# A change to a kernel

A Trainium2 kernel in raw Bass. Each change is traced through the code before it is run; then its result is given, and at the end why.

## The inputs

From the reference program:

~~~python
D_MODEL = 1024
BATCH = 1
SEQ = 512
DEPTH = 2
NORM_EPS = 1e-6
N_BUCKETS = 32
MAX_DISTANCE = 128
N_ATTN_HEADS = 8
SSM_HEADS = 8
SSM_HEAD_DIM = 64
SSM_D_INNER = SSM_HEADS * SSM_HEAD_DIM
SSM_GROUPS = 2
SSM_STATE = 128
SSM_CONV = 4
SSM_CHUNK = 128
SSM_CONV_CH = SSM_D_INNER + 2 * SSM_GROUPS * SSM_STATE
DSA_HEADS = N_ATTN_HEADS
DSA_HEAD_DIM = 64
IDX_HEADS = 4
IDX_DIM = 64
DSA_TOPK = 256
DSA_Q_BLOCK = 128
EVEN_SPLITS = (SSM_D_INNER, SSM_CONV_CH, SSM_HEADS, DSA_HEADS * DSA_HEAD_DIM, DSA_HEAD_DIM, DSA_HEAD_DIM, IDX_HEADS * IDX_DIM, IDX_DIM, IDX_HEADS)
EVEN_COLS = sum(EVEN_SPLITS)
EVEN_MIX = SSM_D_INNER + DSA_HEADS * DSA_HEAD_DIM
NSA_HEADS = N_ATTN_HEADS
NSA_KV_GROUPS = 2
NSA_HEAD_DIM = 128
NSA_KV_DIM = NSA_KV_GROUPS * NSA_HEAD_DIM
CMP_BLOCK = 32
CMP_STRIDE = 16
SEL_BLOCK = 64
SEL_TOPN = 16
WINDOW = 512
NSA_Q_BLOCK = 32
ODD_SPLITS = (NSA_HEADS * NSA_HEAD_DIM,) + (NSA_KV_DIM,) * 6 + (3 * NSA_HEADS,)
ODD_COLS = sum(ODD_SPLITS)
~~~

The reference program's inputs, by name, type and shape:

~~~text
x: float32 [1, 512, 1024]
rel_bias: float32 [32, 8]
attn_norm: float32 [2, 1024]
ffn_norm: float32 [2, 1024]
even_w_in: float32 [1, 1024, 2508]
even_conv_w: float32 [1, 4, 1024]
even_conv_b: float32 [1, 1024]
even_dt_bias: float32 [1, 8]
even_a_log: float32 [1, 8]
even_d_skip: float32 [1, 8]
even_ssm_norm: float32 [1, 512]
even_q_norm: float32 [1, 64]
even_k_norm: float32 [1, 64]
even_w_out: float32 [1, 1024, 1024]
odd_w_in: float32 [1, 1024, 2584]
odd_q_norm: float32 [1, 128]
odd_kc_norm: float32 [1, 128]
odd_ks_norm: float32 [1, 128]
odd_kw_norm: float32 [1, 128]
odd_cmp_pos_k: float32 [1, 32, 128]
odd_cmp_pos_v: float32 [1, 32, 128]
odd_cmp_k_w1: float32 [1, 4096, 128]
odd_cmp_k_w2: float32 [1, 128, 128]
odd_cmp_v_w1: float32 [1, 4096, 128]
odd_cmp_v_w2: float32 [1, 128, 128]
odd_w_out: float32 [1, 1024, 1024]
moe_router_group: float32 [2, 1024, 4]
moe_router_expert: float32 [2, 4, 1024, 8]
moe_w_gate: float32 [2, 32, 1024, 512]
moe_w_up: float32 [2, 32, 1024, 512]
moe_w_down: float32 [2, 32, 512, 1024]
~~~

## The kernel

This version passes the check below. Parts that the changes do not touch are left out, as marked.

~~~python
from contextlib import ExitStack, contextmanager
import numpy as np
import concourse.bass as bass
from concourse import mybir
F32 = mybir.dt.float32
BF16 = mybir.dt.bfloat16
I32 = mybir.dt.int32
ALU = mybir.AluOpType
ACT = mybir.ActivationFunctionType
AX = mybir.AxisListType
P = 128
SEQ, DM = 512, 1024
NT = SEQ // P
KD = DM // P
EPS = 1e-6
NEG = -1e30
CLAMP = 1e20
TAKEN = -3e38
NB, HEADS = 32, 8
# ... lines 20 to 38 left out
OG, OD = 2, 128
# ... lines 40 to 47 left out
MG, EPG = 4, 8
NE = MG * EPG
# ... lines 50 to 55 stand in the diff
NR = MG + NE
FH = FF // 2
EW = 2 * KD * FF + (FF // P) * DM
RING = 3
TRIPS = NE // RING
MORE = SEQ // CAP - 1
O_RING = 0
O_X = RING * EW
O_HT = O_X + NT * DM
O_ROWS = O_HT + KD * SEQ
# ... lines 66 to 76 left out
def wait_apart(eng, *waits):
    waits = [(sem, value if isinstance(value, int) else eng.to_reg(value)) for sem, value in waits]
    if not isinstance(waits[0][1], int):
        eng.wait_ge(waits[0][0], 1)
    for sem, value in waits:
        eng.wait_ge(sem, value)
class Chain:
    def __init__(self, eng, sem):
        self.eng, self.sem, self.n, self.term = eng, sem, 0, None
# ... lines 86 to 92 left out
    def loose(self, ins):
        self.n += 1
        ins.then_inc(self.sem, 1)
    def enter(self, i, per_trip):
        self.term, self.start, self.per = i * per_trip, self.n, per_trip
    def leave(self, trips):
        assert self.n - self.start == self.per, (self.n - self.start, self.per)
        self.n, self.term = self.start + trips * self.per, None
# ... lines 101 to 114 left out
def past(name):
    return COUNTS_ON[name][1] if name in COUNTS_ON else 0
# ... lines 117 to 119 left out
    def sb(self, name, shape, dt=F32):
        return self.ctx.enter_context(self.nc.sbuf_tensor(name, shape, dt))
# ... lines 122 to 126 left out
def bcast_rows(ap, n, parts=P):
    return bass.AP(ap.tensor, ap.offset, [[0, parts], [1, n]])
def split(ap, *dims):
    names = "abcd"[:len(dims)]
    return ap.rearrange(f"p ({' '.join(names)}) -> p {' '.join(names)}", **dict(zip(names, dims)))
def build(nc, ins, out):
    ctx = ExitStack()
    with ctx:
        ctx.enter_context(nc.allow_non_contiguous_dma(reason="small parameters, channels onto partitions"))
        env = Env(nc, ctx)
        sb, S = env.sb, env.s
        dram = lambda name, shape: nc.dram_tensor(name, shape, F32, kind="Internal").ap()
        arena = sb("arena", [P, ARENA])
        bank = [ctx.enter_context(nc.psum_tensor(f"bank{n}", [P, 512], F32)) for n in range(8)]
        def at(off, *dims):
            n = int(np.prod(dims))
            return split(arena[:, off:off + n], *dims) if len(dims) > 1 else arena[:, off:off + n]
        bias_row_d = dram("bias_row_d", [HEADS, BIAS_W])
        y_d = [dram(f"y_d{n}", [2 * NA, 512]) for n in range(2)]
        ident = sb("ident", [P, P])
# ... lines 147 to 151 left out
        score_base = sb("score_base", [P, SEQ])
        minus1 = sb("minus1", [P, 3])
        nhalf = sb("nhalf", [P, 36])
# ... lines 155 to 167 stand in the diff
        NORM = {"n0": 0, "m0n": 1, "n2": 2, "m1n": 3}
        TURN = {"n0": 0, "eo": 1, "m0n": 2, "n2": 3, "oo": 4, "m1n": 5}
        def rows_ready(eng, tag, tiles):
            eng.wait_ge(S("norm_row"), NT * NORM[tag] + tiles)
        def norm_act(act, tag, x_ready):
            for i in range(NT):
                x_ready(act, i)
                nc.scalar.activation(rows[:, i, :], xt[:, i, :], ACT.Square,
                                     accum_out=ss[:, i:i + 1]).then_inc(S("norm_sq"), 1)
# ... lines 177 to 184 left out
        def norm_row(dve, tag, i):
            dve.wait_ge(S("norm_rstd"), NT * NORM[tag] + i + 1)
            dve.wait_ge(S("gain_in"), 16 * (NORM[tag] + 1))
            nc.vector.scalar_tensor_tensor(rows[:, i, :], xt[:, i, :], rstd[:, i:i + 1], gain[:], ALU.mult,
                                           ALU.mult).then_inc(S("norm_row"), 1)
# ... lines 190 to 192 left out
        def turn_pe(pe, tag, src, ready, then=None):
            for i in range(NT + 1):
                if i == NT:
                    if then:
                        then(i - 1)
                    break
                ready(pe, i)
                for half in range(2):
                    if i >= 2:
                        pe.wait_ge(S(f"turn_out{half}"), NT * TURN[tag] + i - 1)
                    for k in range(4):
                        mm = nc.tensor.transpose(bank[(2 * i + half) % 4][:, k * P:(k + 1) * P],
                                                 src(i, 4 * half + k), ident[:])
                    mm.then_inc(S("turned"), 1)
                if then and i >= 1:
                    then(i - 1)
        def turn_evac(eng, tag, dst, i, half):
            eng.wait_ge(S("turned"), 2 * NT * TURN[tag] + 2 * i + half + 1)
            d = dst[:, 4 * half:4 * half + 4, i * P:(i + 1) * P]
            b = split(bank[(2 * i + half) % 4][:, :], 4, P)
            ins_ = nc.vector.tensor_copy(d, b) if half else nc.scalar.activation(d, b, ACT.Copy)
            ins_.then_inc(S(f"turn_out{half}"), 1)
# ... lines 215 to 221 left out
        class Attention:
# ... lines 223 to 346 left out
            def pool(self, pool):
                with pool.Fori(0, self.trips) as it:
                    for s in range(STAGES):
                        for i in range(NT):
# ... lines 351 to 378 stand in the diff
        xtok = at(e0, NT, DI)
# ... lines 380 to 395 left out
        O_EW = e0
# ... lines 397 to 404 left out
        krn = at(O_EW + 3328, NT, P)
        junk = at(O_ROWS + NT * DI, NT, DI)
# ... lines 407 to 416 stand in the diff
        conv_w = sb("conv_w", [P, TAPS, CT])
# ... lines 418 to 442 left out
        def even_sp(sp):
# ... lines 444 to 467 left out
            sp.wait_ge(S("ep_mm"), J_Q)
# ... lines 469 to 474 stand in the diff
            sp.dma_start(T, src).then_inc(S(done), 16)
        def even_pe(pe):
# ... lines 477 to 609 left out
# ... lines 610 to 616 stand in the diff
                turn_evac(act, "n0", hT, i, 0)
            for half in range(2):
                act.wait_ge(S("bias_mm"), half + 1)
                nc.scalar.activation(brow[0:HEADS, half * 512:(half + 1) * 512], bank[4 + half][0:HEADS, :],
                                     ACT.Copy).then_inc(S("brow"), 1)
# ... lines 622 to 680 left out
            for i in range(NT):
# ... lines 682 to 691 left out
                for g in range(SG):
                    nc.scalar.activation(yjunk[:, g * 256:(g + 1) * 256], y_t[:, g * 256:(g + 1) * 256], ACT.Square,
                                         accum_out=ssg[:, g:g + 1]).then_inc(S("y_sq"), 1)
# ... lines 695 to 708 left out
# ... lines 709 to 714 stand in the diff
                nonlocal steps
                steps += 1
                ins_.then_inc(S("pool_const"), 1)
            g_ = nc.gpsimd
            c(g_.memset(ident[:], 0.0)); c(g_.memset(ones[:], 1.0)); c(g_.memset(onesb[:], 1.0)); c(g_.memset(tri[:], 1.0))
# ... lines 720 to 728 stand in the diff
            c(g_.affine_select(out=ident[:], in_=ident[:], compare_op=ALU.not_equal, fill=1.0, base=0,
                               pattern=[[-1, P]], channel_multiplier=1))
# ... lines 731 to 734 left out
            c(g_.affine_select(out=score_base[:, SEQ - P:], in_=score_base[:, SEQ - P:], compare_op=ALU.is_ge, fill=NEG,
                               base=0, pattern=[[-1, P]], channel_multiplier=1))
# ... lines 737 to 775 left out
        def even_dve(dve, link):
# ... lines 777 to 825 left out
            for i in range(NT):
# ... lines 827 to 876 left out
                for g in range(SG):
                    cs = slice(g * 256, (g + 1) * 256)
                    ins_ = v_.scalar_tensor_tensor(rows_m[:, 0, i, cs], y_t[:, cs], ssg[:, g:g + 1], ssm_gain[:, cs],
# ... lines 880 to 891 left out
# ... lines 892 to 898 stand in the diff
# ... lines 899 to 903 left out
        def flat(ap):
            return ap.rearrange("p a b -> p (a b)")
        def even_weigh(a, pool, it, s, m, i):
            return nc.gpsimd.tensor_tensor(a.coef[:, m % 4, :], a.sums[:, m % 4, :], minus1[:, 0:2], ALU.pow)
        def even_finish(a, dve, link, it, s, m, i):
# ... lines 909 to 917 left out
        even_att = Attention("ea", even_branches, loop_pairs, HEADS // 4,
                             [at(RING * EW - SEQ, SEQ), at(O_XBCS, SEQ)],
# ... lines 920 to 926 stand in the diff
# ... lines 927 to 936 left out
        O_OW = 2 * EW
# ... lines 938 to 944 left out
        o_wo = [hT, ow[0]]
        o_mixT = at(O_OW + KD * 512, KD, SEQ)
# ... lines 947 to 980 left out
        def odd_pe(pe):
# ... lines 982 to 1047 left out
            pe.wait_ge(S("oq_out"), past("oq_out") + 2 * NT)
# ... lines 1049 to 1055 stand in the diff
                turn_evac(act, "n2", hT, i, 0)
            def ev(n, dst, src):
                act.wait_ge(S("op_mm"), past("op_mm") + n + 1)
                nc.scalar.activation(dst, src, ACT.Copy).then_inc(S("op_ev"), 1)
# ... lines 1060 to 1090 left out
            for half in range(2):
                for i in range(NT):
                    n = NT * half + i
                    act.wait_ge(S("oq_turned"), past("oq_turned") + n + 1)
                    nc.scalar.activation(oqT[:, 4 * half:4 * half + 4, i * P:(i + 1) * P], split(bank[2 + n % 2][:, :], 4, P),
                                         ACT.Copy, scale=qk_gain[:, 0:1]).then_inc(S("oq_out"), 1)
# ... lines 1097 to 1099 left out
            act.wait_ge(S("oss"), past("oss") + 3 * NT)
# ... lines 1101 to 1106 stand in the diff
            pool.wait_ge(S("opar_in"), past("opar_in") + 16 * 8)
            g_.tensor_scalar(qk_gain[:, 0:1], qk_gain[:, 0:1], OD ** -0.5, None, ALU.mult).then_inc(S("qscale"), 1)
# ... lines 1109 to 1123 left out
        def odd_dve(dve, link):
# ... lines 1125 to 1170 left out
            v_.tensor_tensor(kc_rows, kc_rows, kc_ss[:].unsqueeze(2).broadcast_to((NC, OG, OD)), ALU.mult).then_inc(S("kc_n"), 1)
            query_squares(1)
            scale_queries(1)
            dve.wait_ge(S("T_in1"), past("T_in1") + 16)
# ... lines 1175 to 1181 stand in the diff
            per = HPG // STAGES
# ... lines 1183 to 1217 left out
        odd_att = Attention("oa", [[o_compressed(i), o_branch(i, 0), o_branch(i, 1)] for i in range(NT)],
                            loop_heads, HEADS // STAGES,
                            [at(O_CT + n * SEQ, SEQ) for n in range(STAGES)],
                            [at(O_KROWS + n * TW, TW) for n in range(STAGES)],
# ... lines 1222 to 1239 stand in the diff
        xeT = at(m0, 4, P); m0 += 512
        hidT = at(m0, 2, P); m0 += 256
# ... lines 1242 to 1252 stand in the diff
        oh_g = at(r0, NT, MG); r0 += NT * MG
        es = at(r0, NT, EPG); r0 += NT * EPG
        oh_e = at(r0, 2, NT, EPG); r0 += 2 * NT * EPG
# ... lines 1256 to 1262 stand in the diff
        xrow = at(r0, NE); r0 += NE
# ... lines 1264 to 1267 left out
        pos = at(r0, 2 * NT); r0 += 2 * NT
        base = at(r0, 2 * NT); r0 += 2 * NT
        xbase = at(r0, 2 * NT); r0 += 2 * NT
        over = at(r0, 2 * NT); r0 += 2 * NT
        onesr = at(r0, NE); r0 += NE
        is_slot = at(r0, 2 * NT, 2, CAP); r0 += 2 * NT * P
        named = at(r0, 2 * NT, NE); r0 += 2 * NT * NE
        row_f = at(r0, NE); r0 += NE
# ... lines 1276 to 1301 stand in the diff
                    for h in range(2):
# ... lines 1303 to 1336 left out
        def rows_of_slots(dve, link, out_, src, f, missing, ready):
            dve.wait_ge(*ready)
# ... lines 1339 to 1366 stand in the diff
            pick_rows().then_inc(S(f"{t}_picked"), 1)
        def rows_out(act, t, c):
            act.wait_ge(S(f"{t}_picked"), c + 2)
            act.wait_ge(S(f"{t}_xturn"), c + 1)
            copy_picked().then_inc(S(f"{t}_rows"), 1)
# ... lines 1372 to 1402 left out
            nc.vector.tensor_tensor(hid, act_g, bank[1][:, FH:2 * FH], ALU.mult).then_inc(S(f"{t}_hid"), 1)
# ... lines 1404 to 1420 stand in the diff
            eng.wait_ge(S(f"{t}_yfree"), NE * (L + 1) + RING)
        def further(eng, t, layer, body, first=None, last=None, none=None):
            eng.wait_ge(S("m_routed"), past("m_routed") + layer + 1)
# ... lines 1424 to 1443 left out
        def moe_sp(sp, L, mixed, prev_norm, att):
# ... lines 1445 to 1448 left out
            for g in range(MG):
                sp.dma_start(router_w[L][:, :, MG + g * EPG:MG + (g + 1) * EPG],
                             ins["moe_router_expert"][L, g].rearrange("(k p) e -> p k e", p=P)).then_inc(S(f"{t}_rw"), 16)
            att.done(sp)
# ... lines 1453 to 1461 stand in the diff
                sp.wait_ge(S(f"{t}_dn"), c + 2 + L * NE)
                down_weights(sp, t, L, c + RING, u)
            with sp.Fori(0, TRIPS - 1) as it:
                for u in range(RING):
                    next_weights(it * RING + u, u)
            for u in range(NE - RING * TRIPS):
                next_weights(RING * (TRIPS - 1) + u, u)
            if L == 0:
                odd_early(sp)
            def body(j):
                sp.wait_ge(S(f"{x}_step"), j * X_STEPS + 1)
                e = sp.value_load(more_i[0:1, bass.ds(j + 1, 1)], min_val=0, max_val=NE - 1)
                weights(sp, x, L, e, 0)
# ... lines 1475 to 1478 left out
        def moe_pe(pe, L):
            t, x = "m", f"mx{L}"
            pe.sem_inc(S(f"{x}_step"), 1)
            if L == 0:
                pe.sem_inc(S(f"{t}_dn"), 1)
# ... lines 1484 to 1500 stand in the diff
                    mm = nc.tensor.matmul(bank[5][:, i * NE:(i + 1) * NE], (tri_strict if j == i else onesb)[:], oh_sum[:, j, :],
# ... lines 1502 to 1504 left out
            mm.then_inc(S(f"{t}_cnt"), 1)
            pe.wait_ge(S(f"{t}_hi"), NT * (L + 1))
            pe.wait_ge(S(f"{t}_mid"), NT * (L + 1))
            pe.wait_ge(S(f"{t}_lo"), NT * (L + 1))
# ... lines 1509 to 1519 stand in the diff
                    x_turn(pe, t, c + 1)
# ... lines 1521 to 1526 stand in the diff
                x_step(pe, x, j, X_ONES)
# ... lines 1528 to 1536 left out
                gate_up_mms(0).then_inc(S(f"{x}_step"), 1)
                x_step(pe, x, j, X_HID)
                turn_hidden().then_inc(S(f"{x}_step"), 1)
                x_step(pe, x, j, X_HT)
# ... lines 1541 to 1564 stand in the diff
            nc.scalar.activation(small[:, 8, :], small[:, 8, :], ACT.Exp).then_inc(S(f"{t}_exp"), 1)
            rows_out(act, t, L * NE)
            x_out(act, t, L * NE)
            rows_out(act, t, L * NE + 1)
            def body(e, c, cu, u, after):
                silu(act, t, c)
                if after >= 1:
                    x_out(act, t, c + 1)
                if after >= 2:
                    rows_out(act, t, c + 2)
                y_out(act, t, c, u)
            per_expert(act, L, body)
            def more(j):
                x_step(act, x, j, X_SLOTS)
                copy_picked().then_inc(S(f"{x}_step"), 1)
                x_step(act, x, j, X_TURN)
                copy_x().then_inc(S(f"{x}_step"), 1)
                x_step(act, x, j, X_GU)
                nc.scalar.activation(act_g, bank[1][:, 0:FH], ACT.Silu).then_inc(S(f"{x}_step"), 1)
                x_step(act, x, j, X_DN)
                nc.scalar.activation(yb[:, 0, :], bank[3][:, :], ACT.Copy).then_inc(S(f"{x}_step"), 1)
            further(act, t, L, more, last=lambda n: wait_apart(act, (S(f"{x}_step"), n * X_STEPS + 1)),
                    none=lambda: fence(act, t, L))
            for i in range(NT):
                act.dma_start(y_rows[:, :, i, :], y_d[L].rearrange("(t k h) c -> t k (h c)", k=2, h=2)[i * P:(i + 1) * P]).then_inc(S(f"{t}_yin{i}"), 16)
# ... lines 1590 to 1600 stand in the diff
                scatter_y(t, L, e % RING, e)
# ... lines 1602 to 1610 left out
        def moe_dve(dve, L, link):
            t, x = "m", f"mx{L}"
            v_ = nc.vector
# ... lines 1614 to 1624 stand in the diff
                return ap.unsqueeze(2).broadcast_to((P, NT, n))
# ... lines 1626 to 1640 left out
            v_.tensor_tensor(small[:, 8, :], small[:, 6, :], small[:, 5, :], ALU.subtract).then_inc(S(f"{t}_d"), 1)
            for k in range(2):
                ins_ = v_.tensor_tensor(oh[:, k].rearrange("p i (g e) -> p i g e", g=MG), oh_g.unsqueeze(3).broadcast_to((P, NT, MG, EPG)),
# ... lines 1644 to 1649 stand in the diff
            link(v_.tensor_scalar(small[:, 9, :], small[:, 8, :], 1.0, None, ALU.add))
# ... lines 1651 to 1686 stand in the diff
                          (S(f"{t}_slots"), L + 1)).then_inc(S(f"{t}_slot_rows"), 1)
# ... lines 1688 to 1691 left out
            link(v_.tensor_scalar(more_i[:], more_f, float(NE - 1), None, ALU.min))
# ... lines 1693 to 1710 stand in the diff
                more_link.leave(NX)
                x_step(dve, x, j, X_G)
                nc.vector.tensor_tensor(hid, act_g, bank[1][:, FH:2 * FH], ALU.mult).then_inc(S(f"{x}_step"), 1)
# ... lines 1714 to 1743 left out
# ... lines 1744 to 1752 stand in the diff
# ... lines 1753 to 1781 left out
~~~

## The check

Each version is built for the chip and then run in the instruction-level simulator with its race detector on. The run must end, and the outputs must be finite and agree with the reference within bounds. A version can fail by a data race, a semaphore race, a deadlock, NaN or inf, wrong values, a read of memory that it has not written, or a refusal by the build. The simulator fills memory that was never written with NaN and refuses most reads of bytes that still belong to an earlier tile. The race detector takes semaphore waits and drains, with what follows from them, as order. Queue order serves between TensorE's matmuls and transposes, except in the row-tile case below; on another engine it does not order a compute instruction's write after an earlier compute instruction's read, whatever the distance. It also counts as data races, when nothing orders them, two engines on one PSUM bank and 32-partition quadrant, reads included; two matmuls from different row tiles of one tiling mode into one bank and quadrant; and two Pool instructions in which different Q7 cores both read or both write the same 16 partitions, the cores being counted from each operand's start partition. A wait on an engine's compute instruction covers its earlier compute instructions. Most reads of SBUF or PSUM bytes last written under another tensor's name are refused, padding included.

## Change 1, to the kernel above

~~~diff
--- before.py
+++ after.py
@@ -50,6 +50,7 @@
 FF = 512
 NA = 2 * SEQ
 CAP = 64
+AWAY = 1000
 NX = (NA - 1) // (CAP + 1)
 NBLK = NE + NX
 ROWS = NBLK * CAP
@@ -155,13 +156,24 @@
         iota32 = sb("iota32", [P, NE])
         row_off = sb("row_off", [P, NE])
         more_at = sb("more_at", [P, MORE])
-        first_rows = sb("first_rows", [P, CAP])
+        slots = sb("slots", [P, CAP])
         y_row = sb("y_row", [P, 2, NT])
         half_row = sb("half_row", [P, 1])
         slot_row = sb("slot_row", [P, NE + 1], I32)
         gain = sb("gain", [P, DM])
         ss = sb("ss", [P, NT])
         rstd = sb("rstd", [P, NT])
+        def half_of(ap):
+            return ap.bitcast(BF16)
+        HB = DM // 2
+        spare = [at(O_HT + n * HB, HB) for n in range(8)]
+        parts = [[half_of(spare[n]) for n in range(4)],
+                 [half_of(spare[4 + n]) for n in range(4)],
+                 [half_of(score_base[:]), half_of(at(O_ROWS, HB)), half_of(gain[:, 0:HB]), half_of(gain[:, HB:DM])]]
+        mT = at(2 * EW + 2 * KD * FF, KD, SEQ)
+        O_ROUTE = 2 * EW + KD * FF
+        rT = at(O_ROUTE, SEQ)
+        router_w = [sb(f"router_w{n}", [P, KD, NR]) for n in range(2)]
         xt = at(O_X, NT, DM)
         hT = at(O_HT, KD, SEQ)
         rows = at(O_ROWS, NT, DM)
@@ -351,28 +363,114 @@
                             self.weights_of(pool, it, s, i)
             def done(self, eng):
                 eng.wait_ge(self.sem("o"), self.after[2] + O_FIRST)
-        def outproj_pe(pe, tag, mixT, wo):
+        def mix_turn_bank(i, half):
+            return bank[(2 * i + half) % 3]
+        def outproj_pe(pe, tag, mixT, wo, L):
+            nt = f"m{L}n"
             turned(pe, tag)
-            for half in range(2):
-                pe.wait_ge(S(f"{tag}_w{half}"), past(f"{tag}_w{half}") + 16)
-                for i in range(NT):
-                    n = half * NT + i
-                    if n >= 4:
-                        pe.wait_ge(S(f"{tag}_add"), past(f"{tag}_add") + n - 3)
-                    for k in range(KD):
-                        mm = nc.tensor.matmul(bank[4 + n % 4][:, :], mixT[:, k, i * P:(i + 1) * P], wo[half][:, k, :],
-                                              start=(k == 0), stop=(k == KD - 1))
-                    mm.then_inc(S(f"{tag}_mm"), 1)
-        def outproj_dve(dve, tag, next_tag):
+            def project(half, i):
+                n = half * NT + i
+                if i == 0:
+                    pe.wait_ge(S(f"{tag}_w{half}"), past(f"{tag}_w{half}") + 16)
+                if n >= 4:
+                    pe.wait_ge(S(f"{tag}_add"), past(f"{tag}_add") + n - 3)
+                for k in range(KD):
+                    mm = nc.tensor.matmul(bank[4 + n % 4][:, :], mixT[:, k, i * P:(i + 1) * P], wo[half][:, k, :],
+                                          start=(k == 0), stop=(k == KD - 1))
+                mm.then_inc(S(f"{tag}_mm"), 1)
+            def turn(i):
+                rows_ready(pe, nt, i + 1)
+                for half in range(2):
+                    if 2 * i + half >= 3:
+                        pe.wait_ge(S(f"turn_out{1 - half}"), NT * TURN[nt] + (2 * i + half - 3) // 2 + 1)
+                    for k in range(4):
+                        mm = nc.tensor.transpose(mix_turn_bank(i, half)[:, k * P:(k + 1) * P],
+                                                 rows[:, i, (4 * half + k) * P:(4 * half + k + 1) * P], ident[:])
+                    mm.then_inc(S("turned"), 1)
+            def route(i):
+                if i == 0:
+                    pe.wait_ge(S("m_rw"), past("m_rw") + 16 * 5 * (L + 1))
+                for half in range(2):
+                    pe.wait_ge(S(f"turn_out{half}"), NT * TURN[nt] + i + 1)
+                for k in range(KD):
+                    mm = nc.tensor.matmul(bank[3][0:NR, i * P:(i + 1) * P], router_w[L][:, k, :], mT[:, k, i * P:(i + 1) * P],
+                                          start=(k == 0), stop=(k == KD - 1))
+                if i >= NT - 2:
+                    mm.then_inc(S("m_rmm"), 1)
+            for i in range(NT):
+                project(0, i)
+            project(1, 0)
+            project(1, 1)
+            turn(0)
+            project(1, 2)
+            turn(1)
+            route(0)
+            project(1, 3)
+            turn(2)
+            route(1)
+            route(2)
+            turn(3)
+            route(3)
+            pe.wait_ge(S("m_rT"), 2 * (L + 1))
+            for i in range(NT):
+                mm = nc.tensor.transpose(bank[4][:, i * NR:(i + 1) * NR], rT[0:NR, i * P:(i + 1) * P], ident[0:NR, 0:NR])
+            mm.then_inc(S("m_lgt"), 1)
+        def outproj_act(act, tag, L):
+            nt = f"m{L}n"
+            for i in range(NT):
+                act.wait_ge(S(f"{tag}_add"), past(f"{tag}_add") + NT + i + 1)
+                nc.scalar.activation(rows[:, i, :], xt[:, i, :], ACT.Square,
+                                     accum_out=ss[:, i:i + 1]).then_inc(S("norm_sq"), 1)
+                if i >= 1:
+                    mix_turn_out(act, nt, i - 1, 0)
+                rows_ready(act, nt, i + 1)
+                nc.scalar.activation(parts[0][i], rows[:, i, :], ACT.Copy).then_inc(S("m_hi"), 1)
+                if i >= 1:
+                    middle_part(act, L, i - 1)
+            mix_turn_out(act, nt, NT - 1, 0)
+            for n, cols in enumerate((slice(0, 3 * P), slice(3 * P, 4 * P))):
+                act.wait_ge(S("m_rmm"), past("m_rmm") + 2 * L + n + 1)
+                nc.scalar.activation(rT[0:NR, cols], bank[3][0:NR, cols], ACT.Copy).then_inc(S("m_rT"), 1)
+            middle_part(act, L, NT - 1)
+        def outproj_dve(dve, tag, L):
+            nt = f"m{L}n"
             for half in range(2):
                 for i in range(NT):
                     n = half * NT + i
                     dve.wait_ge(S(f"{tag}_mm"), past(f"{tag}_mm") + n + 1)
                     xs = xt[:, i, half * 512:(half + 1) * 512]
                     nc.vector.tensor_tensor(xs, xs, bank[4 + n % 4][:, :], ALU.add).then_inc(S(f"{tag}_add"), 1)
-                    if half == 1 and i >= 1:
-                        norm_row(dve, next_tag, i - 1)
-            norm_row(dve, next_tag, NT - 1)
+                    if half == 1:
+                        if i >= 1:
+                            mix_turn_out(dve, nt, i - 1, 1)
+                        norm_row(dve, nt, i)
+                        if i >= 1:
+                            rest_part(dve, L, i - 1)
+                        if i == NT - 2:
+                            low_part(dve, L, 0)
+                            low_part(dve, L, 1)
+            mix_turn_out(dve, nt, NT - 1, 1)
+            low_part(dve, L, 2)
+            rest_part(dve, L, NT - 1)
+        def mix_turn_out(eng, nt, i, half):
+            eng.wait_ge(S("turned"), 2 * NT * TURN[nt] + 2 * i + half + 1)
+            d = mT[:, 4 * half:4 * half + 4, i * P:(i + 1) * P]
+            b = split(mix_turn_bank(i, half)[:, :], 4, P)
+            ins_ = nc.vector.tensor_copy(d, b) if half else nc.scalar.activation(d, b, ACT.Copy)
+            ins_.then_inc(S(f"turn_out{half}"), 1)
+        def rest_part(dve, L, i):
+            dve.wait_ge(S("m_hi"), NT * L + i + 1)
+            nc.vector.tensor_tensor(rows[:, i, :], rows[:, i, :], parts[0][i], ALU.subtract).then_inc(S("m_rest"), 1)
+        def middle_part(act, L, i):
+            act.wait_ge(S("m_rest"), NT * L + i + 1)
+            nc.scalar.activation(parts[1][i], rows[:, i, :], ACT.Copy).then_inc(S("m_mid"), 1)
+        def low_part(dve, L, i):
+            dve.wait_ge(S("m_mid"), NT * L + i + 1)
+            if i == 1:
+                dve.wait_ge(S("m_lo"), NT * L + 1)
+            if i >= 2:
+                dve.wait_ge(S("norm_row"), NT * (NORM[f"m{L}n"] + 1))
+            nc.vector.tensor_tensor(parts[2][i], rows[:, i, :], parts[1][i], ALU.subtract).then_inc(S("m_lo"), 1)
         e0 = O_RING
         T = at(e0, HEADS, TW); e0 += HEADS * TW
         xbcT = at(e0, CT, SEQ + TAPS - 1)
@@ -407,10 +505,10 @@
         kjunk = at(O_EW + 3328, NT, HD)
         tap = [at(O_ROWS + NT * DI, TAPS - 1, SEQ), at(O_QROWS, TAPS - 1, SEQ)]
         yjunk = at(O_EW + 3584, DI)
-        e_wo = [hT, at(O_EW + KD * 512, KD, 512)]
+        e_wo = [hT, at(2 * EW + KD * 512, KD, 512)]
         relu = at(O_ROWS, 2, SEQ)
         rows_m = at(O_ROWS, 2, NT, DI)
-        mixT = at(O_EW, KD, SEQ)
+        mixT = at(2 * EW, KD, SEQ)
         table = at(O_QROWS, BIAS_W)
         brow = at(O_QROWS + BIAS_W, BIAS_W)
         relb = sb("relb", [NB + 1, HEADS])
@@ -469,6 +567,8 @@
             sp.dma_start(ssm_gain, bcast_rows(ins["even_ssm_norm"][0], DI)).then_inc(S("ssm_gain_in"), 16)
             sp.wait_ge(S("ep_mm"), J_END)
             sp.dma_start(e_wo[0], ins["even_w_out"][0, :, 0:512].rearrange("(k p) c -> p k c", p=P)).then_inc(S("eo_w0"), 16)
+            sp.wait_ge(S("ssm_row"), NT)
+            sp.wait_ge(S("qk_turned"), 1)
             sp.dma_start(e_wo[1], ins["even_w_out"][0, :, 512:1024].rearrange("(k p) c -> p k c", p=P)).then_inc(S("eo_w1"), 16)
         def load_bias(sp, done):
             src = bass.AP(bias_row_d.tensor, 0, [[1, P], [BIAS_W, HEADS], [1, TW]])
@@ -610,7 +710,7 @@
             even_att.done(pe)
             pe.wait_ge(S("ssm_row"), NT)
             turn_pe(pe, "eo", lambda i, k: rows_m[:, k // 4, i, (k % 4) * P:(k % 4 + 1) * P], lambda e, i: None)
-            outproj_pe(pe, "eo", mixT, e_wo)
+            outproj_pe(pe, "eo", mixT, e_wo, 0)
         def even_act(act):
             norm_act(act, "n0", lambda e, i: e.wait_ge(S("x_in"), 16 * NT))
             for i in range(NT):
@@ -709,6 +809,7 @@
             even_att.act(act)
             for i in range(NT):
                 turn_evac(act, "eo", mixT, i, 0)
+            outproj_act(act, "eo", 0)
         def even_pool(pool):
             steps = 0
             def c(ins_):
@@ -720,9 +821,9 @@
             c(g_.memset(tri_strict[:], 1.0)); c(g_.memset(score_base[:], 0.0)); c(g_.memset(nhalf[:], -0.5))
             c(g_.memset(minus1[:], -1.0))
             c(g_.iota(iota32[:], [[1, NE]], base=0, channel_multiplier=0, allow_small_or_imprecise_dtypes=True))
-            c(g_.iota(row_off[:], [[CAP, NE]], base=0, channel_multiplier=0, allow_small_or_imprecise_dtypes=True))
+            c(g_.iota(row_off[:], [[CAP, NE]], base=AWAY, channel_multiplier=0, allow_small_or_imprecise_dtypes=True))
             c(g_.iota(more_at[:], [[CAP, MORE]], base=CAP, channel_multiplier=0, allow_small_or_imprecise_dtypes=True))
-            c(g_.iota(first_rows[:], [[1, CAP]], base=0, channel_multiplier=0, allow_small_or_imprecise_dtypes=True))
+            c(g_.iota(slots[:], [[1, CAP]], base=-AWAY, channel_multiplier=0, allow_small_or_imprecise_dtypes=True))
             c(g_.iota(y_row[:], [[2, 2], [4 * P, NT]], base=1, channel_multiplier=4, allow_small_or_imprecise_dtypes=True))
             c(g_.iota(half_row[:], [[1, 1]], base=0, channel_multiplier=1, allow_small_or_imprecise_dtypes=True))
             pool.wait_ge(S("pool_const"), steps)
@@ -892,7 +993,7 @@
             even_att.dve(dve, link)
             for i in range(NT):
                 turn_evac(dve, "eo", mixT, i, 1)
-            outproj_dve(dve, "eo", "m0n")
+            outproj_dve(dve, "eo", 0)
         @contextmanager
         def loop_pairs(eng, link=None):
             with eng.Fori(0, HEADS // 4) as it:
@@ -920,7 +1021,7 @@
                              [at(O_SCORE + n * 2 * TW, 2, TW) for n in range(STAGES)],
                              lambda it, s: flat(eqT[:, bass.ds(2 * it + s, 1), :]),
                              lambda it, s: split(arena[:, 0:HEADS * TW], HEADS // 2, 2, TW)[:, bass.ds(2 * it + s, 1), :, :],
-                             O_EW, even_weigh, even_finish)
+                             2 * EW + 2 * KD * 512, even_weigh, even_finish)
         o0 = HEADS * TW
         oqT = at(o0, HEADS, SEQ); o0 += HEADS * SEQ
         O_KROWS = o0
@@ -1049,7 +1150,7 @@
             odd_att.pe(pe)
             odd_att.done(pe)
             turn_pe(pe, "oo", lambda i, k: rows[:, i, k * P:(k + 1) * P], lambda e, i: None)
-            outproj_pe(pe, "oo", o_mixT, o_wo)
+            outproj_pe(pe, "oo", o_mixT, o_wo, 1)
         def odd_act(act):
             norm_act(act, "n2", lambda e, i: e.wait_ge(S("m_x"), 2 * i + 2))
             for i in range(NT):
@@ -1101,6 +1202,7 @@
             odd_att.act(act)
             for i in range(NT):
                 turn_evac(act, "oo", o_mixT, i, 0)
+            outproj_act(act, "oo", 1)
         def odd_pool(pool):
             g_ = nc.gpsimd
             norm_pool(pool, "n2")
@@ -1175,7 +1277,7 @@
             odd_att.dve(dve, link)
             for i in range(NT):
                 turn_evac(dve, "oo", o_mixT, i, 1)
-            outproj_dve(dve, "oo", "m1n")
+            outproj_dve(dve, "oo", 1)
         @contextmanager
         def loop_heads(eng, link=None):
             links = 2 * M + STAGES
@@ -1222,18 +1324,10 @@
                             lambda it, s: flat(oqT[:, bass.ds(2 * it + s, 1), :]),
                             lambda it, s: flat(T[:, bass.ds(2 * it + s, 1), :]),
                             o_work, odd_weigh, odd_finish, before=even_att)
-        router_w = [sb(f"router_w{n}", [P, KD, NR]) for n in range(2)]
         weight = sb("weight", [P, 2, NT])
         more_i = sb("more_i", [P, 1 + NX], I32)
         dest_f = sb("dest_f", [P, 2 * NT])
         blk_rows = sb("blk_rows", [P, CAP])
-        def half_of(ap):
-            return ap.bitcast(BF16)
-        HB = DM // 2
-        spare = [at(O_HT + n * HB, HB) for n in range(8)]
-        parts = [[half_of(gain[:, 0:HB]), half_of(gain[:, HB:DM]), half_of(score_base[:]), half_of(spare[4])],
-                 [half_of(spare[n]) for n in range(4)],
-                 [half_of(spare[5]), half_of(spare[6]), half_of(spare[7]), half_of(at(O_ROWS, HB))]]
         m0 = O_ROWS + HB
         pick = split(half_of(at(m0, NT * CAP // 2)), NT, CAP); m0 += NT * CAP // 2
         xe = at(m0, 512); m0 += 512
@@ -1242,11 +1336,12 @@
         act_g = at(m0, FH); m0 += FH
         hid = at(m0, FH); m0 += FH
         yb = at(m0, RING, 512); m0 += RING * 512
+        place = at(m0, NT, NE); m0 += NT * NE
         assert m0 <= O_ROWS + NT * DM
         y_rows = at(O_HT, 2, NT, DM)
         wgu = [at(u * EW, 2, KD, FF) for u in range(RING)]
         wd = [at(u * EW + 2 * KD * FF, FF // P, DM) for u in range(RING)]
-        r0 = 2 * EW + 2 * KD * FF
+        r0 = O_ROUTE + SEQ
         lgt = at(r0, NT, NR); r0 += NT * NR
         cand = at(r0, NT, EPG); r0 += NT * EPG
         eqs = at(r0, NT, EPG); r0 += NT * EPG
@@ -1256,7 +1351,6 @@
         prod = at(r0, 2 * NT, NE); r0 += 2 * NT * NE
         oh = at(r0, 2, NT, NE); r0 += 2 * NT * NE
         oh_sum = split(arena[:, r0:r0 + NT * NE // 2].bitcast(BF16), NT, NE); r0 += NT * NE // 2
-        before = at(r0, NT, NE); r0 += NT * NE
         load = at(r0, NE); r0 += NE
         xn = at(r0, NE); r0 += NE
         xend = at(r0, NE); r0 += NE
@@ -1276,26 +1370,22 @@
         no_row = at(r0, NE); r0 += NE
         x_slot = at(EW, 2 * NT, 2, CAP)
         x_row_f, x_no_row = at(EW + 1024, 1), at(EW + 1025, 1)
-        assert r0 <= RING * EW
+        assert r0 <= O_ROUTE + KD * FF
+        def one_weight(sp, t, layer, e, u, n):
+            src = ins[("moe_w_gate", "moe_w_up")[n]][layer, bass.ds(e, 1)].rearrange("e (h p j) f -> p (e h) (j f)", h=2, j=4)
+            sp.dma_start(wgu[u][:, n].rearrange("p (h j) f -> p h (j f)", h=2), src).then_inc(S(f"{t}_wgu{u}"), 16)
         def gate_up_weights(sp, t, layer, e, u):
-            for n, name in enumerate(("moe_w_gate", "moe_w_up")):
-                src = ins[name][layer, bass.ds(e, 1)].rearrange("e (h p j) f -> p (e h) (j f)", h=2, j=4)
-                sp.dma_start(wgu[u][:, n].rearrange("p (h j) f -> p h (j f)", h=2), src).then_inc(S(f"{t}_wgu{u}"), 16)
+            for n in range(2):
+                one_weight(sp, t, layer, e, u, n)
         def down_weights(sp, t, layer, e, u):
             src = ins["moe_w_down"][layer, bass.ds(e, 1)].rearrange("e (h p j) d -> p (e h) (j d)", h=2, j=2)
             sp.dma_start(wd[u].rearrange("p (h j) d -> p h (j d)", h=2), src).then_inc(S(f"{t}_wd{u}"), 16)
         def weights(sp, t, layer, e, u):
             gate_up_weights(sp, t, layer, e, u)
             down_weights(sp, t, layer, e, u)
-        def pick_ones(link):
-            for i in range(NT):
-                first = nc.vector.tensor_scalar(pick[:, i, :], blk_rows[:], dest_f[:, i:i + 1], None, ALU.is_equal)
-                (link if i == NT - 1 else link.loose)(first)
-            for i in range(NT):
-                both = nc.vector.scalar_tensor_tensor(pick[:, i, :], blk_rows[:], dest_f[:, NT + i:NT + i + 1],
-                                                      pick[:, i, :], ALU.is_equal, ALU.add)
-                link.loose(both) if i < NT - 1 else link(both)
-            return nc.vector.tensor_scalar(blk_rows[:], blk_rows[:], float(CAP), None, ALU.add)
+        def pick_ones(e):
+            return nc.vector.tensor_tensor(pick, place[:, :, bass.ds(e, 1)].broadcast_to((P, NT, CAP)),
+                                           slots[:].unsqueeze(1).broadcast_to((P, NT, CAP)), ALU.is_equal)
         def pick_rows():
             for part in range(3):
                 for i in range(NT):
@@ -1339,28 +1429,13 @@
             link.loose(nc.vector.tensor_scalar(missing, src, 0.5, 4.0 * NA, ALU.is_lt, ALU.mult))
             link(nc.vector.tensor_scalar(f, src, half_row[:, 0:1], None, ALU.add))
             return nc.vector.tensor_tensor(out_, f, missing, ALU.add)
-        def high_part(act, t, L, i):
-            nc.scalar.activation(parts[0][i], rows[:, i, :], ACT.Copy).then_inc(S(f"{t}_hi"), 1)
-        def middle_part(act, t, L, i):
-            if i < NT - 1:
-                act.wait_ge(S(f"{t}_rest"), (NT - 1) * L + i + 1)
-            else:
-                act.wait_ge(S(f"{t}_rest_last"), L + 1)
-            nc.scalar.activation(parts[1][i], rows[:, i, :], ACT.Copy).then_inc(S(f"{t}_mid"), 1)
-        def rest(eng, op, t, L, i):
-            eng.wait_ge(S(f"{t}_hi"), NT * L + i + 1)
-            op(rows[:, i, :], rows[:, i, :], parts[0][i],
-               ALU.subtract).then_inc(S(f"{t}_rest" if i < NT - 1 else f"{t}_rest_last"), 1)
-        def low_part(eng, op, t, L, i):
-            eng.wait_ge(S(f"{t}_mid"), NT * L + i + 1)
-            op(parts[2][i], rows[:, i, :], parts[1][i], ALU.subtract).then_inc(S(f"{t}_lo"), 1)
         (X_ONES, X_PICKED, X_SLOTS, X_ROWS, X_TURN, X_XT, X_GU, X_G, X_HID, X_HTURN, X_HT, X_DN, X_COPIED, X_Y) = range(1, 15)
         X_STEPS = 14
         def x_step(eng, x, j, step):
             eng.wait_ge(S(f"{x}_step"), j * X_STEPS + 1 + step)
-        def ones_for(dve, t, c, link):
-            wait_apart(dve, (S(f"{t}_picked"), c + 1))
-            pick_ones(link).then_inc(S(f"{t}_ones"), 1)
+        def ones_for(dve, t, c, e):
+            dve.wait_ge(S(f"{t}_picked"), c + 1)
+            pick_ones(e).then_inc(S(f"{t}_ones"), 1)
         def picked(pe, t, c):
             pe.wait_ge(S(f"{t}_ones"), c + 1)
             pe.wait_ge(S(f"{t}_rows"), c + 1)
@@ -1404,17 +1479,18 @@
         def hid_out(dve, t, c):
             dve.wait_ge(S(f"{t}_hturn"), c + 2)
             nc.vector.tensor_copy(hidT, split(bank[2][:, 0:2 * P], 2, P)).then_inc(S(f"{t}_hT"), 1)
-        def per_expert(eng, L, body, link=None):
-            with eng.Fori(0, TRIPS) as it:
-                if link:
-                    link.enter(it, 2 * NT * RING)
+        def per_expert(eng, L, body, first=None):
+            def one(e, cu, u, after):
+                body(e, e + L * NE, cu + L * uses(u), u, after)
+            for u in range(RING):
+                one(u, 0, u, 2)
+                if u == 0 and first:
+                    first()
+            with eng.Fori(1, TRIPS) as it:
                 for u in range(RING):
-                    body(it * RING + u, it * RING + u + L * NE, it + L * uses(u), u, 2)
-                if link:
-                    link.leave(TRIPS)
+                    one(it * RING + u, it, u, 2)
             for u in range(NE - RING * TRIPS):
-                e = RING * TRIPS + u
-                body(e, e + L * NE, TRIPS + L * uses(u), u, NE - 1 - e)
+                one(RING * TRIPS + u, TRIPS, u, NE - 1 - RING * TRIPS - u)
         def uses(u):
             return TRIPS + (1 if u < NE - RING * TRIPS else 0)
         def fence(eng, t, L):
@@ -1453,9 +1529,11 @@
             for u in range(2):
                 weights(sp, t, L, u, u)
             sp.wait_ge(S(f"{mixed}_add"), past(f"{mixed}_add") + 2 * NT)
-            gate_up_weights(sp, t, L, 2, 2)
+            one_weight(sp, t, L, 2, 2, 0)
+            sp.wait_ge(S("m_rmm"), past("m_rmm") + 2 * (L + 1))
+            down_weights(sp, t, L, 2, 2)
             sp.wait_ge(S(f"{t}_routed"), past("m_routed") + L + 1)
-            down_weights(sp, t, L, 2, 2)
+            one_weight(sp, t, L, 2, 2, 1)
             def next_weights(c, u):
                 sp.wait_ge(S(f"{t}_gu"), c + 1 + L * NE)
                 gate_up_weights(sp, t, L, c + RING, u)
@@ -1484,17 +1562,6 @@
                 pe.sem_inc(S(f"{t}_hturn"), 1)
                 pe.sem_inc(S(f"{t}_xturn"), 1)
                 pe.sem_inc(S(f"{t}_picked"), 1)
-            def route(i):
-                if i == 0:
-                    pe.wait_ge(S(f"{t}_rw"), past("m_rw") + 16 * 5 * (L + 1))
-                for half in range(2):
-                    pe.wait_ge(S(f"turn_out{half}"), NT * TURN[f"m{L}n"] + i + 1)
-                for k in range(KD):
-                    mm = nc.tensor.matmul(bank[4][:, i * NR:(i + 1) * NR], hT[:, k, i * P:(i + 1) * P], router_w[L][:, k, :],
-                                          start=(k == 0), stop=(k == KD - 1))
-                if i == NT - 1:
-                    mm.then_inc(S(f"{t}_rmm"), 1)
-            turn_pe(pe, f"m{L}n", lambda i, k: rows[:, i, k * P:(k + 1) * P], lambda e, i: rows_ready(e, f"m{L}n", i + 1), route)
             pe.wait_ge(S(f"{t}_oh"), past("m_oh") + L + 1)
             for i in range(NT):
                 for j in range(i + 1):
@@ -1509,11 +1576,12 @@
             picked(pe, t, L * NE)
             x_turn(pe, t, L * NE)
             picked(pe, t, L * NE + 1)
-            pe.wait_ge(S(f"{t}_named"), L + 1)
-            for n in range(2 * NT):
-                mm = nc.tensor.matmul(bank[5][:, 0:NE], flat(is_slot[:, n]), named[:, n, :],
-                                      start=(n == 0), stop=(n == 2 * NT - 1))
-            mm.then_inc(S(f"{t}_slots"), 1)
+            def slot_names():
+                pe.wait_ge(S(f"{t}_named"), L + 1)
+                for n in range(2 * NT):
+                    mm = nc.tensor.matmul(bank[5][:, 0:NE], flat(is_slot[:, n]), named[:, n, :],
+                                          start=(n == 0), stop=(n == 2 * NT - 1))
+                mm.then_inc(S(f"{t}_slots"), 1)
             def body(e, c, cu, u, after):
                 gate_up(pe, t, c, cu, u)
                 if after >= 1:
@@ -1521,6 +1589,8 @@
                 if after >= 2:
                     picked(pe, t, c + 2)
                 hid_turn(pe, t, c)
+                if isinstance(e, int) and e == 0:
+                    slot_names()
                 down(pe, t, c, cu, u)
             per_expert(pe, L, body)
             def more(j):
@@ -1541,24 +1611,13 @@
                 pe.wait_ge(S(f"{x}_wd0"), 16 * (j + 1))
                 down_mms(0).then_inc(S(f"{x}_step"), 1)
             further(pe, t, L, more)
-        def moe_act(act, L, x_ready):
+        def moe_act(act, L):
             t, x = "m", f"mx{L}"
             if L == 0:
                 act.sem_inc(S(f"{t}_xT"), 1)
                 act.sem_inc(S(f"{t}_y"), 1)
                 act.sem_inc(S(f"{t}_rows"), 1)
                 act.sem_inc(S(f"{t}_yfree"), RING)
-            norm_act(act, f"m{L}n", x_ready)
-            for i in range(NT):
-                turn_evac(act, f"m{L}n", hT, i, 0)
-                if i == 0:
-                    rows_ready(act, f"m{L}n", NT)
-                if i < NT - 1:
-                    high_part(act, t, L, i)
-            act.wait_ge(S(f"{t}_rmm"), past("m_rmm") + L + 1)
-            high_part(act, t, L, NT - 1)
-            for i in range(NT):
-                middle_part(act, t, L, i)
             act.wait_ge(S(f"{t}_d"), 2 * L + 1)
             nc.scalar.activation(small[:, 0:4, :], small[:, 0:4, :], ACT.Exp).then_inc(S(f"{t}_exp"), 1)
             act.wait_ge(S(f"{t}_d"), 2 * L + 2)
@@ -1590,11 +1649,6 @@
         def moe_pool(pool, L):
             t, x = "m", f"mx{L}"
             norm_pool(pool, f"m{L}n")
-            rest(pool, nc.gpsimd.tensor_tensor, t, L, NT - 1)
-            for i in range(NT):
-                if i == NT - 1:
-                    pool.wait_ge(S(f"{t}_lo"), NT * L + 1)
-                low_part(pool, nc.gpsimd.tensor_tensor, t, L, i)
             pool.wait_ge(S(f"{t}_slot_rows"), L + 1)
             for e in range(NE):
                 pool.wait_ge(S(f"{t}_y"), L * NE + e + 2)
@@ -1614,11 +1668,7 @@
             if L == 0:
                 dve.sem_inc(S(f"{t}_hid"), 1)
                 dve.sem_inc(S(f"{t}_hT"), 1)
-            for i in range(NT):
-                turn_evac(dve, f"m{L}n", hT, i, 1)
-                if i >= 1:
-                    rest(dve, v_.tensor_tensor, t, L, i - 1)
-            dve.wait_ge(S(f"{t}_rmm"), past("m_rmm") + L + 1)
+            dve.wait_ge(S("m_lgt"), L + 1)
             link(v_.tensor_copy(lgt, split(bank[4][:, 0:NT * NR], NT, NR)))
             gl_, el_ = lgt[:, :, 0:MG], lgt[:, :, MG:].rearrange("p i (g e) -> p i g e", g=MG)
             def bc(ap, n):
@@ -1644,6 +1694,13 @@
                                         oh_e[:, k].unsqueeze(2).broadcast_to((P, NT, MG, EPG)), ALU.mult)
                 link(ins_)
             v_.tensor_tensor(oh_sum, oh[:, 0], oh[:, 1], ALU.add).then_inc(S(f"{t}_oh"), 1)
+            low_part(dve, L, NT - 1)
+            dve.wait_ge(S(f"{t}_oh"), past("m_oh") + L + 1)
+            dve.wait_ge(S("m_lo"), NT * (L + 1))
+            dve.wait_ge(S(f"{t}_cnt"), past("m_cnt") + L + 1)
+            link(v_.scalar_tensor_tensor(place, oh_sum, -float(AWAY), split(bank[5][:, 0:NT * NE], NT, NE), ALU.mult, ALU.add))
+            for e in range(2):
+                ones_for(dve, t, L * NE + e, e)
             dve.wait_ge(S(f"{t}_exp"), 2 * L + 1)
             link(v_.tensor_reduce(small[:, 7, :].unsqueeze(2), small[:, 0:4, :].rearrange("p g i -> p i g"), AX.X, ALU.add))
             dve.wait_ge(S(f"{t}_exp"), 2 * L + 2)
@@ -1651,36 +1708,31 @@
             link(v_.tensor_tensor(small[:, 9, :], small[:, 9, :], small[:, 7, :], ALU.mult))
             link(v_.reciprocal(weight[:, 0, :], small[:, 9, :]))
             link(v_.tensor_tensor(weight[:, 1, :], weight[:, 0, :], small[:, 8, :], ALU.mult))
-            dve.wait_ge(S(f"{t}_cnt"), past("m_cnt") + L + 1)
-            link.loose(v_.tensor_copy(before, split(bank[5][:, 0:NT * NE], NT, NE)))
             link.loose(v_.memset(onesr, 1.0))
             link(v_.tensor_copy(load, bank[6][:, 0:NE]))
             link(v_.tensor_tensor(cmp_, load.unsqueeze(2).broadcast_to((P, NE, MORE)), more_at[:].unsqueeze(1).broadcast_to((P, NE, MORE)), ALU.is_gt))
             link(v_.tensor_reduce(xn.unsqueeze(2), cmp_, AX.X, ALU.add))
             link(v_.tensor_tensor_scan(xend, onesr, xn, 0.0, ALU.mult, ALU.add))
             link(v_.tensor_tensor(xrow, xend, xn, ALU.subtract))
-            link(v_.tensor_scalar(xrow, xrow, float(CAP), float(CAP * NE - CAP), ALU.mult, ALU.add))
+            link(v_.tensor_scalar(xrow, xrow, float(CAP), float(CAP * NE - CAP + AWAY), ALU.mult, ALU.add))
             ohf = oh.rearrange("p k i e -> p (k i) e")
             for k in range(2):
                 (link if k else link.loose)(v_.tensor_tensor(
-                    split(prod.rearrange("p a b -> p (a b)"), 2, NT, NE)[:, k], oh[:, k], before, ALU.mult))
+                    split(prod.rearrange("p a b -> p (a b)"), 2, NT, NE)[:, k], oh[:, k], place, ALU.mult))
             link(v_.tensor_reduce(pos.unsqueeze(2), prod, AX.X, ALU.add))
             for tab, o in ((row_off[:], base), (xrow, xbase)):
                 link(v_.tensor_tensor(prod, ohf, tab.unsqueeze(1).broadcast_to((P, 2 * NT, NE)), ALU.mult))
                 link(v_.tensor_reduce(o.unsqueeze(2), prod, AX.X, ALU.add))
-            link(v_.tensor_scalar(over, pos, float(CAP), None, ALU.is_ge))
+            link(v_.tensor_scalar(over, pos, float(CAP - AWAY), None, ALU.is_ge))
             link(v_.tensor_tensor(xbase, xbase, base, ALU.subtract))
             link(v_.tensor_tensor(xbase, xbase, over, ALU.mult))
             link(v_.tensor_tensor(base, pos, base, ALU.add))
-            link.loose(v_.tensor_copy(blk_rows[:], first_rows[:]))
+            link.loose(v_.tensor_scalar(blk_rows[:], slots[:], float(AWAY + NE * CAP), None, ALU.add))
             link(v_.tensor_tensor(dest_f[:], base, xbase, ALU.add))
-            dve.wait_ge(S(f"{t}_lo"), NT * L + 1)
-            for c in range(2):
-                ones_for(dve, t, L * NE + c, link)
             link.loose(v_.tensor_tensor(named, ohf, flat(y_row[:]).unsqueeze(2).broadcast_to((P, 2 * NT, NE)), ALU.mult))
             for r in range(2):
                 ins_ = v_.tensor_tensor(is_slot[:, :, r, :], pos.unsqueeze(2).broadcast_to((P, 2 * NT, CAP)),
-                                        first_rows[:].unsqueeze(1).broadcast_to((P, 2 * NT, CAP)), ALU.is_equal)
+                                        slots[:].unsqueeze(1).broadcast_to((P, 2 * NT, CAP)), ALU.is_equal)
                 if r:
                     ins_.then_inc(S(f"{t}_named"), 1)
             rows_of_slots(dve, link, slot_row[:, 0:NE], bank[5][:, 0:NE], row_f, no_row,
@@ -1693,18 +1745,20 @@
             dve.sem_inc(S(f"{t}_routed"), 1)
             def body(e, c, cu, u, after):
                 if after >= 2:
-                    ones_for(dve, t, c + 2, link)
+                    ones_for(dve, t, c + 2, e + 2)
                 hidden(dve, t, c)
                 hid_out(dve, t, c)
-            per_expert(dve, L, body, link)
+            per_expert(dve, L, body)
             more_link = Chain(dve, S(f"{x}_chain"))
             def more(j):
                 dve.wait_ge(S(f"{x}_step"), j * X_STEPS + 1)
-                more_link.enter(j, 2 * NT + 4)
+                more_link.enter(j, 5)
                 for r in range(2):
-                    more_link.loose(v_.tensor_tensor(x_slot[:, :, r, :], dest_f[:].unsqueeze(2).broadcast_to((P, 2 * NT, CAP)),
-                                                     blk_rows[:].unsqueeze(1).broadcast_to((P, 2 * NT, CAP)), ALU.is_equal))
-                pick_ones(more_link).then_inc(S(f"{x}_step"), 1)
+                    same = v_.tensor_tensor(x_slot[:, :, r, :], dest_f[:].unsqueeze(2).broadcast_to((P, 2 * NT, CAP)),
+                                            blk_rows[:].unsqueeze(1).broadcast_to((P, 2 * NT, CAP)), ALU.is_equal)
+                    (more_link if r else more_link.loose)(same)
+                more_link(v_.tensor_scalar(blk_rows[:], blk_rows[:], float(CAP), None, ALU.add))
+                v_.tensor_tensor(pick, x_slot[:, 0:NT, 0, :], x_slot[:, NT:, 0, :], ALU.add).then_inc(S(f"{x}_step"), 1)
                 x_step(dve, x, j, X_PICKED)
                 rows_of_slots(dve, more_link, slot_row[:, NE:NE + 1], bank[5][:, 0:1], x_row_f, x_no_row,
                               (S(f"{x}_step"), 1)).then_inc(S(f"{x}_step"), 1)
@@ -1744,9 +1798,9 @@
         @block.scalar
         def _(act):
             even_act(act)
-            moe_act(act, 0, lambda e, i: e.wait_ge(S("eo_add"), NT + i + 1))
+            moe_act(act, 0)
             odd_act(act)
-            moe_act(act, 1, lambda e, i: e.wait_ge(S("oo_add"), past("oo_add") + NT + i + 1))
+            moe_act(act, 1)
         @block.gpsimd
         def _(pool):
             even_pool(pool)
~~~

### Trace

1. Hunks in order.
   - AWAY=1000. `slots` replaces `first_rows`; `parts`, `mT`, `rT` and `router_w` move up.
   - `outproj_pe/act/dve` now carry the second norm, turns, routing and bf16 splits: banks 0-2 (turns), 3 (route), 4-7 (projection), then 4 for logits; semaphores `turned`, `turn_out*`, `m_hi/m_rest/m_mid/m_lo`, `m_rmm`, `m_rT`, `m_lgt`.
   - `e_wo[1]`, `mixT` and the even attention's work area move to 2*EW and up, with two SP waits.
   - Pool constants take an offset of AWAY.
   - `place` replaces `before`; `r0` starts at `O_ROUTE + SEQ`.
   - The weight DMAs of slot 2 are split; `pick_ones` becomes one compare.
   - `per_expert` peels its first trip; `slot_names` moves into body 0.
   - moe_act, moe_pool and moe_dve lose their norm and split work.
   - The `more` chain has 5 links.

2. Addresses (fp32 columns). EW = 2*8*512 + 4*1024 = 12288, so 2*EW = 24576. `mixT` is 24576..28672, `e_wo[1]` 28672..32768, `mT` 32768..36864 (equal to wd[2]). `rT` is 28672..29184 and routing scratch starts at 29184, below 32768 by its assert. `place` is the last item of the rows area: 512+128+512+512+256+256+256+1536+128 = 4096, exactly NT*DM, so that assert holds.

3. Does `rT` overwrite `e_wo[1]` (layer 0) or `o_mixT` (28672..32768, layer 1) too early? ACT writes `rT` after `m_rmm`, raised by route(2). PE has by then issued project(1,3) ahead of it, matmuls complete in program order, and a wait covers earlier instructions. Closed by `act.wait_ge(S("m_rmm"), ...)`.

4. Turn banks. Index q = 2i+half uses bank q%3. q=3 (bank 0, turn 1 half 1) waits turn_out0 >= base+1, the evacuation of q=0. q=4 waits turn_out1 >= base+1 (q=1); q=5 waits turn_out0 >= base+2 (q=2); q=6 turn_out1 >= base+2 (q=3); q=7 turn_out0 >= base+3 (q=4). Each reuse has its reader covered by `(2 * i + half - 3) // 2 + 1`.

5. Does the interleave deadlock? DVE at half 1, i=2 does add 6, mix_turn_out(1,1), norm_row(2), rest_part(1), low_part(0), low_part(1). The last waits `m_mid` 2, from ACT's i=2 trip, which needs add 6, turn(1), rows_ready 3 and `m_rest` 2; all were issued ahead of that wait. PE's turn(1) follows project(1,2), and project(1,3) needs only add count 4. Nothing in this chain waits on itself.

6. Splits. parts[0][0..3] lie on `hT`, which is wo[0]; ACT's first write follows rows_ready 1, hence add 4, hence project(1,0), after all wo[0] reads. parts[2][1] lies on rows[:,0,0:512]; its writer waits `m_lo` for low_part(0), and `m_mid` 2 follows ACT's mix_turn_out(1), hence turn(0)'s reads of that row. Gain halves wait for all four norm rows. These hold.

7. Bank 3, the route accumulator. The writes are `bank[3][0:NR, i * P:(i + 1) * P]`; NR = 4+32 = 36, so quadrants 0 and 1. `m_rmm` is raised by route(2) and by route(3). PE issues route(2), turn(3), route(3). ACT issues mix_turn_out(3,0), then for n=0 waits `past("m_rmm") + 2 * L + 1`, and copies `bank[3][0:NR, 0:384]`. For layer 0 this is the first increment, from route(2).
   Question: is that copy ordered with route(3)'s eight matmuls into bank 3, columns 384..512?

8. PE before route(3) waits only `turn_out0` and `turn_out1` >= NT*TURN+4. turn_out0's fourth comes from ACT's mix_turn_out(3,0), issued just before the copy, so that wait covers nothing of the copy. turn_out1's comes from DVE's mix_turn_out(3,1). The one semaphore the copy raises is `m_rT`, which PE waits on only after route(3).

9. In the other direction, the n=0 copy waits for a count of 1, which route(2) already gave; route(3) supplies only the second. ACT's turn(3) evacuation orders the copy after the first half of turn(3), not after route(3). So one event frees both: once mix_turn_out(3,0) ends, ACT starts reading bank 3 and PE, when DVE's half is done, starts writing it. No edge either way.

10. Do the disjoint columns help? The Trainium skill's PSUM page says that two engines on one bank and quadrant collide at any address, disjoint columns included, and that guarding must be by bank and quadrant. Both accesses touch quadrants 0 and 1 of bank 3, so the column split 0:3P against 3P:4P does not separate them. The n=1 copy waits for count 2 and is ordered; only n=0 is exposed, in both layers.

11. Remaining places, briefly.
   - `place` = count - 1000*oh: for a chosen expert -1000+position, otherwise a count of at least 0, while `slots` are -1000..-937; only chosen positions match.
   - `over` compares with CAP-AWAY. `base` adds AWAY back through `row_off`, and `xrow` adds AWAY too. `blk_rows` starts at slots+1000+NE*CAP, which is NE*CAP.
   - In `more`, the chain counts 2 (slots) + 1 (blk_rows) + 2 in `rows_of_slots` = 5, matching `enter(j, 5)`.
   - The wd[2] DMA waits both `m_rmm`, so all `mT` reads are over. wgu[2][:,1], which covers the routing scratch, waits `m_routed`.
   - `slot_names` writes bank 5 after `m_named`, behind DVE's read of it for `place`.

12. Weighing: arithmetic, addresses, turn banks and waiting chains hold on the printed lines. The one open item is steps 7-10: ACT's first copy out of bank 3 beside PE's route(3) into the same bank and quadrants, unordered on every schedule and likely overlapping in time. It is met in layer 0 before any output. The forecast is a data race, as a PSUM bank conflict.

Verdict before the run: it fails with a data race (chance of passing: 6 in 100).

### Result

The version failed with a data race.

~~~text
PsumBankConflict: PSUM bank conflict (core 0): PE WRITE(bank3) and the earlier Activation READ(bank3) both use PSUM bank 3, partitions 0-31, and nothing orders them: the earlier instruction is Activation instruction #228 and engine PE is only synchronized with Activation instructions through #227.
Prior Instruction I-4309 : ACT Activation wait:S[bias_mm]>=3 out=[dt.float32@arena_set+28672:[[49152, 36], [1, 384]]] in=[dt.float32@bank3_set:[[512, 36], [1, 384]], 0, 1, 0] func=ActivationFunctionType.Copy  update:S[m_rT]++1
Current Instruction I-1367 :  PE Matmult wait:S[turn_out1]>=12 out=[dt.float32@bank3_set+384:[[512, 36], [1, 128]]] in=[dt.float32@arena_set+33152:[[49152, 128], [1, 128]], dt.float32@router_w0_set:[[288, 128], [1, 36]]] start_tensor_calc=True stop_tensor_calc=False tile_size=(128, 64) tile_position=(0, 0) 
~~~

## Trying a fix

Steps 7 to 10 found this: I-4309 is the n=0 copy, I-1367 the first matmul of route(3), both on bank 3. Moving route(3) to idle bank 5 keeps the early copy. Separately, `slot_names` behind `picked` and `hid_turn` deadlocks with DVE's `m_slots` wait.

~~~diff
--- before.py
+++ after.py
@@ -394,5 +394,5 @@
                     pe.wait_ge(S(f"turn_out{half}"), NT * TURN[nt] + i + 1)
                 for k in range(KD):
-                    mm = nc.tensor.matmul(bank[3][0:NR, i * P:(i + 1) * P], router_w[L][:, k, :], mT[:, k, i * P:(i + 1) * P],
+                    mm = nc.tensor.matmul(bank[3 if i < NT - 1 else 5][0:NR, i * P:(i + 1) * P], router_w[L][:, k, :], mT[:, k, i * P:(i + 1) * P],
                                           start=(k == 0), stop=(k == KD - 1))
                 if i >= NT - 2:
@@ -431,5 +431,5 @@
             for n, cols in enumerate((slice(0, 3 * P), slice(3 * P, 4 * P))):
                 act.wait_ge(S("m_rmm"), past("m_rmm") + 2 * L + n + 1)
-                nc.scalar.activation(rT[0:NR, cols], bank[3][0:NR, cols], ACT.Copy).then_inc(S("m_rT"), 1)
+                nc.scalar.activation(rT[0:NR, cols], bank[3 + 2 * n][0:NR, cols], ACT.Copy).then_inc(S("m_rT"), 1)
             middle_part(act, L, NT - 1)
         def outproj_dve(dve, tag, L):
@@ -1585,4 +1585,6 @@
             def body(e, c, cu, u, after):
                 gate_up(pe, t, c, cu, u)
+                if isinstance(e, int) and e == 0:
+                    slot_names()
                 if after >= 1:
                     x_turn(pe, t, c + 1)
@@ -1590,6 +1592,4 @@
                     picked(pe, t, c + 2)
                 hid_turn(pe, t, c)
-                if isinstance(e, int) and e == 0:
-                    slot_names()
                 down(pe, t, c, cu, u)
             per_expert(pe, L, body)
~~~

turn(3) waits for four norm rows, hence for every projection add, so bank 5 is free for route(3); its copy waits for the second `m_rmm`, and later bank 5 writes follow `m_rT`. `slot_names` now precedes `picked(c + 2)`, whose third `m_ones` DVE gives only after `m_slots`. Its own wait, `m_named`, needs nothing later from PE. The remaining risk is another fault in the expert loop or layer 1, beyond the point the failing run reached. Chance of passing: 77 in 100.

The patched version passed the check.

The pass bears out the bank split together with the move of `slot_names`; neither part was run alone, and the patched version was not run on a chip. The split cures the race and keeps the early copy. The deadlock follows from printed lines through `picked`; the part given to `hid_turn` rests on left-out lines. Given up is the place of `slot_names` behind body 0's `x_turn`, `picked` and `hid_turn`.

## Why change 1 failed

The deciding rule is from the Trainium skill's PSUM page: order is needed per bank and 32-partition quadrant, whatever the columns. Before the change `m_rmm` rose only at `i == NT - 1`, and DVE copied the logits out of bank 4 after it, so no reader of that bank ran beside a route matmul.

The second rule is that a wait must not need an instruction that its own engine reaches only after that wait. PE's `picked(pe, t, c + 2)` in body 0 needs the third `m_ones`. DVE gives that in its own body 0, behind `rows_of_slots`, which waits for `m_slots`. The change put the raise of `m_slots` after that `picked`; before, it stood ahead of `per_expert`.

A chip is open to the race where the two accesses overlap in time. The PSUM page measured TensorE writes against ScalarE reads on disjoint columns: error 1004, and reads mostly wrong.

The trace in hindsight. Steps 7 to 9 decided the race, and step 10 supplied the bank and quadrant rule. The "count of 1" in step 9 is relative to `past("m_rmm")`; the printed wait of 3 puts that offset at 2. Step 1 is wrong in two of its listings: `mT` and `rT` are new and not moved, and the norm and split work does not all leave, since `moe_pool` keeps `norm_pool(pool, f"m{L}n")` and `moe_dve` gains `low_part(dve, L, NT - 1)`. Neither touches the forecast.

Step 12 is wrong that the waiting chains hold and that one item is open: step 11 checked `slot_names` for its bank and `m_named`, but not who waits for `m_slots`. The failing run stopped at the race before it could show that cycle, and no run showed it by itself. The patched version passed with both mended, layer 1 included.

To carry over. When a PSUM result is evacuated in pieces while TensorE fills the remaining columns of the same bank, check that a wait orders each copy and each later matmul, in either direction, or that they touch different banks or different 32-partition quadrants; disjoint columns do not separate the two engines. When a producer moves later in one engine's program, check that no wait ahead of it depends on its consumer.
